# Final normalisation tail: reciprocal root moved into PSUM, a ScalarE copy for GpSimd, and output stores split over two queues

A Trainium2 kernel in raw Bass, reviewed for correctness before it was run.

## The reference

~~~python
import jax, jax.numpy as jnp
from jax import lax
import numpy as np
D_MODEL = 1024
BATCH = 1
SEQ = 512
DEPTH = 1
DEC_BATCH = 1
DEC_SEQ = 32
PAST_LEN = 512
CHUNK = 64
MIX_WIDTH = D_MODEL
WIDTH_A = MIX_WIDTH // 2
WIDTH_B = MIX_WIDTH - WIDTH_A
IN_COLS = 3 * WIDTH_A + 2 * WIDTH_B
CONV_A = 3
CONV_B = 31
N_KEYS = 128
N_EXPERTS = N_KEYS * N_KEYS
PEER_HEADS = 8
PEER_TOPK = 16
D_KEY = 128
PEER_BLOCK = 128
EPS = 1e-6
kernel_name = 'hymba_style_conv_hybrid_peer_stream_step'
def rmsnorm(x, g):
    xf = x.astype(jnp.float32)
    y = xf * lax.rsqrt(jnp.mean(xf * xf, axis=-1, keepdims=True) + EPS)
    return (y * g.astype(jnp.float32)).astype(x.dtype)
def layernorm(x, g, b):
    xf = x.astype(jnp.float32)
    mu = jnp.mean(xf, axis=-1, keepdims=True)
    xc = xf - mu
    y = xc * lax.rsqrt(jnp.mean(xc * xc, axis=-1, keepdims=True) + EPS)
    return (y * g.astype(jnp.float32) + b.astype(jnp.float32)).astype(x.dtype)
def causal_dwconv(hist, x, w):
    k = w.shape[0]
    xp = jnp.concatenate([hist.astype(x.dtype), x], axis=1)
    y = lax.conv_general_dilated(xp, w[:, None, :].astype(x.dtype), window_strides=(1,), padding='VALID',
                                 dimension_numbers=('NWC', 'WIO', 'NWC'), feature_group_count=x.shape[-1])
    return y, xp[:, -(k - 1):]
def token_mixers(xn, hist_a, hist_b, w_in, conv_a_w, conv_b_w, conv_b_b, conv_norm_g, conv_norm_b,
                 out_norm_a_g, out_norm_b_g, w_out):
    proj = jnp.einsum('bld,de->ble', xn, w_in)
    h_a, c_a, b_a, v_b, g_b = jnp.split(
        proj, [WIDTH_A, 2 * WIDTH_A, 3 * WIDTH_A, 3 * WIDTH_A + WIDTH_B], axis=-1)
    conv_out_a, new_a = causal_dwconv(hist_a, c_a * h_a, conv_a_w)
    y_a = rmsnorm(b_a * conv_out_a, out_norm_a_g)
    glu = v_b * jax.nn.sigmoid(g_b)
    conv_out_b, new_b = causal_dwconv(hist_b, glu, conv_b_w)
    z = jax.nn.silu(layernorm(conv_out_b + conv_b_b.astype(glu.dtype), conv_norm_g, conv_norm_b))
    y_b = rmsnorm(z, out_norm_b_g)
    y = jnp.einsum('ble,ed->bld', jnp.concatenate([y_a, y_b], axis=-1), w_out)
    return y, new_a, new_b
def peer_tokens(xt, w_q, sub_keys, u_experts, v_experts):
    q = jnp.einsum('td,de->te', xt, w_q).reshape(xt.shape[0], PEER_HEADS, 2, D_KEY)
    s = jnp.einsum('thpc,hpkc->thpk', q, sub_keys).astype(jnp.float32)
    s1, i1 = lax.top_k(s[:, :, 0], PEER_TOPK)
    s2, i2 = lax.top_k(s[:, :, 1], PEER_TOPK)
    cand = (s1[..., :, None] + s2[..., None, :]).reshape(xt.shape[0], PEER_HEADS, PEER_TOPK * PEER_TOPK)
    top_s, j = lax.top_k(cand, PEER_TOPK)
    e = (jnp.take_along_axis(i1, j // PEER_TOPK, axis=-1) * N_KEYS
         + jnp.take_along_axis(i2, j % PEER_TOPK, axis=-1))
    gate = jax.nn.softmax(top_s, axis=-1).astype(xt.dtype)
    u = jnp.take(u_experts, e, axis=0)
    v = jnp.take(v_experts, e, axis=0)
    act = jax.nn.gelu(jnp.einsum('td,thkd->thk', xt, u), approximate=False)
    return jnp.einsum('thk,thkd->td', gate * act, v)
def peer(xn, w_q, sub_keys, u_experts, v_experts):
    n, l, d = xn.shape
    t = n * l
    xt = xn.reshape(t, d)
    fn = lambda blk: peer_tokens(blk, w_q, sub_keys, u_experts, v_experts)
    if t % PEER_BLOCK == 0 and t > PEER_BLOCK:
        out = lax.map(fn, xt.reshape(t // PEER_BLOCK, PEER_BLOCK, d)).reshape(t, d)
    else:
        out = fn(xt)
    return out.reshape(n, l, d)
def trunk(x, hist_a, hist_b, norm_mix_g, w_in, conv_a_w, conv_b_w, conv_b_b, conv_norm_g, conv_norm_b,
          out_norm_a_g, out_norm_b_g, w_out, norm_ffn_g, w_q, sub_keys, u_experts, v_experts, final_norm_g):
    new_a, new_b = [], []
    for layer in range(DEPTH):
        y, ha, hb = token_mixers(rmsnorm(x, norm_mix_g[layer]), hist_a[layer], hist_b[layer], w_in[layer],
                                 conv_a_w[layer], conv_b_w[layer], conv_b_b[layer], conv_norm_g[layer],
                                 conv_norm_b[layer], out_norm_a_g[layer], out_norm_b_g[layer], w_out[layer])
        h = x + y
        x = h + peer(rmsnorm(h, norm_ffn_g[layer]), w_q[layer], sub_keys[layer], u_experts[layer], v_experts[layer])
        new_a.append(ha)
        new_b.append(hb)
    return rmsnorm(x, final_norm_g), jnp.stack(new_a), jnp.stack(new_b)
def setup_inputs(seed: int = 0) -> dict:
    key = jax.random.key(seed)
    ks = jax.random.split(key, 20)
    f32 = jnp.float32
    def nrm(k, shape, scale):
        return jax.random.normal(k, shape, f32) * scale
    def gain(k, shape):
        return 1.0 + 0.05 * jax.random.normal(k, shape, f32)
    return {
        'x_prompt': nrm(ks[0], (BATCH, SEQ, D_MODEL), 1.0),
        'x_sample': nrm(ks[1], (DEC_BATCH, DEC_SEQ, D_MODEL), 1.0),
        'cache_conv_a': nrm(ks[2], (DEPTH, DEC_BATCH, CONV_A - 1, WIDTH_A), 1.0),
        'cache_conv_b': nrm(ks[3], (DEPTH, DEC_BATCH, CONV_B - 1, WIDTH_B), 1.0),
        'norm_mix_g': gain(ks[4], (DEPTH, D_MODEL)),
        'w_in': nrm(ks[5], (DEPTH, D_MODEL, IN_COLS), D_MODEL ** -0.5),
        'conv_a_w': nrm(ks[6], (DEPTH, CONV_A, WIDTH_A), CONV_A ** -0.5),
        'conv_b_w': nrm(ks[7], (DEPTH, CONV_B, WIDTH_B), CONV_B ** -0.5),
        'conv_b_b': nrm(ks[8], (DEPTH, WIDTH_B), 0.02),
        'conv_norm_g': gain(ks[9], (DEPTH, WIDTH_B)),
        'conv_norm_b': nrm(ks[10], (DEPTH, WIDTH_B), 0.02),
        'out_norm_a_g': gain(ks[11], (DEPTH, WIDTH_A)),
        'out_norm_b_g': gain(ks[12], (DEPTH, WIDTH_B)),
        'w_out': nrm(ks[13], (DEPTH, MIX_WIDTH, D_MODEL), MIX_WIDTH ** -0.5),
        'norm_ffn_g': gain(ks[14], (DEPTH, D_MODEL)),
        'w_q': nrm(ks[15], (DEPTH, D_MODEL, PEER_HEADS * 2 * D_KEY), D_MODEL ** -0.5),
        'sub_keys': nrm(ks[16], (DEPTH, PEER_HEADS, 2, N_KEYS, D_KEY), D_KEY ** -0.5),
        'u_experts': nrm(ks[17], (DEPTH, N_EXPERTS, D_MODEL), D_MODEL ** -0.5),
        'v_experts': nrm(ks[18], (DEPTH, N_EXPERTS, D_MODEL), PEER_HEADS ** -0.5),
        'final_norm_g': gain(ks[19], (D_MODEL,)),
    }
def reference(x_prompt, x_sample, cache_conv_a, cache_conv_b, norm_mix_g, w_in, conv_a_w, conv_b_w, conv_b_b,
              conv_norm_g, conv_norm_b, out_norm_a_g, out_norm_b_g, w_out, norm_ffn_g, w_q, sub_keys,
              u_experts, v_experts, final_norm_g):
    zeros_a = jnp.zeros((DEPTH, x_prompt.shape[0], CONV_A - 1, WIDTH_A), x_prompt.dtype)
    zeros_b = jnp.zeros((DEPTH, x_prompt.shape[0], CONV_B - 1, WIDTH_B), x_prompt.dtype)
    y_prompt, conv_a_prompt, conv_b_prompt = trunk(
        x_prompt, zeros_a, zeros_b, norm_mix_g, w_in, conv_a_w, conv_b_w, conv_b_b, conv_norm_g, conv_norm_b,
        out_norm_a_g, out_norm_b_g, w_out, norm_ffn_g, w_q, sub_keys, u_experts, v_experts, final_norm_g)
    y_sample, conv_a_sample, conv_b_sample = trunk(
        x_sample, cache_conv_a, cache_conv_b, norm_mix_g, w_in, conv_a_w, conv_b_w, conv_b_b, conv_norm_g,
        conv_norm_b, out_norm_a_g, out_norm_b_g, w_out, norm_ffn_g, w_q, sub_keys, u_experts, v_experts,
        final_norm_g)
    return (y_prompt, y_sample, conv_a_prompt, conv_b_prompt, conv_a_sample, conv_b_sample)
_drawn_inputs = setup_inputs
def setup_inputs(seed=0):
    import zlib
    import numpy as np
    out = dict(_drawn_inputs(seed))
    spreads = {}
    factors = {'conv_norm_b': 3.316}
    for name, (base, spread) in spreads.items():
        noise = np.random.default_rng([zlib.crc32(name.encode()), seed]).standard_normal(out[name].shape)
        drawn = base * np.exp(spread * noise) if base else spread * noise
        out[name] = __import__('jax').numpy.asarray(drawn.astype(out[name].dtype))
    for name, factor in factors.items():
        out[name] = (out[name] * factor).astype(out[name].dtype)
    return out
~~~

## The kernel before

This version passed the check below.

Parts that the change does not touch are left out, as marked.

~~~python
from contextlib import ExitStack
import concourse.bass as bass
from concourse import mybir
F32 = mybir.dt.float32
F32R = mybir.dt.float32r
U32 = mybir.dt.uint32
I32 = mybir.dt.int32
F16 = mybir.dt.float16
ALU = mybir.AluOpType
ACT = mybir.ActivationFunctionType
AX_X = mybir.AxisListType.X
P = 128
D = 1024
KC = D // P
T_PROMPT, T_SAMPLE = 512, 32
T = T_PROMPT + T_SAMPLE
HALF = T // 2
WIDTH = 512
WC = WIDTH // P
TAPS_A, TAPS_B = 3, 31
HIST_A, HIST_B = TAPS_A - 1, TAPS_B - 1
PAD_A = 2 * HIST_A + T
PAD_B = 2 * HIST_B + T
HEADS, TOPK, NKEYS = 8, 16, 128
TILES = T // P
EPS = 1e-6
POOL_Y = 3
Y_PIECES = ((POOL_Y, 5), (0, 2), (5, 7), (2, POOL_Y), (7, KC))
POOL_SQ = 3
SQ_X = KC - POOL_SQ
SQ_H = SQ_X + 3 * WC
SQ_Y = SQ_H + KC + 2
XQ = 4
RING = 4
N_IN, N_OUT, N_Q = 5 * WC, KC, 2 * HEADS
N_U = NKEYS
N_V = NKEYS
GROUP = 16
GROUPS = N_V // GROUP
QUARTER = 4
QUARTERS = GROUP // QUARTER
GATE_PIECES = 3
OUTPUTS = 2 * KC
FIRST_OUT = N_IN
FIRST_Q = FIRST_OUT + N_OUT
FIRST_U = FIRST_Q + N_Q
FIRST_V = FIRST_U + N_U
N_UNITS = FIRST_V + N_V
GATE_UP = 2.0 ** 14
GATHERED = 160
DENSE = T - GATHERED
DHALF = DENSE // 2
TILE_AT = tuple(t * P for t in range(TILES))
DTILES = TILES - 1
PACKED = GATHERED - P
PACKED_AT = T - PACKED
PARTS = P // PACKED
PACKED_HEADS = HEADS // PARTS
GT = 32
GTS = DENSE // GT
BATCH = 4
BATCHES = GT // BATCH
U_BEFORE = 18
U_AFTER = N_U // RING - U_BEFORE - GTS
LOW_LAP = FIRST_V // RING
WHOLE = HEADS * TOPK
SLOTS = WHOLE + PACKED_HEADS * TOPK
GATE_ROWS = TILES * HEADS + PACKED_HEADS
ROWS_RING = 8
EARLY_HEADS = 2
DOTS_FIRST = (0, 2, 2, 2)
DOTS_DENSE = (8, 8) + 6 * (10,)
DOTS_PACKED = 8
DOTS_A_GROUP = 5
DOTS_EARLY = sum(DOTS_FIRST) + sum(DOTS_DENSE) + DOTS_PACKED
DOTS_BEFORE = DOTS_EARLY + GTS * DOTS_A_GROUP
FIRST_SUM, LAST_SUM = 3, N_V - 8
AHEAD = 3
MADE_AHEAD = AHEAD + 1
# ... lines 80 to 83 left out
FIRST_FETCH = FIRST_Q + 7
DOTS_AT = ((0, 0), (4, 0), (10, 6), (15, 14), (19, 22), (28, 22), (74, 82), (80, DOTS_EARLY),
# ... lines 86 to 95 left out
PARAMS = {}
N_PARAMS = 0
# ... lines 98 to 102 left out
CACHE_A = WC * 2 * HIST_A
N_CACHE = CACHE_A + WC * 2 * HIST_B
def build(nc, stream, x_t, params, sub_keys, u_rows, v_rows, final_g, y_t, y_rows, caches):
    gates_dram = nc.dram_tensor("gates_dram", (GTS, P, NKEYS, GT), F32, kind="Internal").ap()
    acts_dram = nc.dram_tensor("acts_dram", (N_U // 2, P, 2 * DENSE), F32, kind="Internal").ap()
    with ExitStack() as ctx:
        def sb_in(stack, name, shape, dt=F32):
            return stack.enter_context(nc.sbuf_tensor(name, shape, dt))
        def sb(name, shape, dt=F32):
            return sb_in(ctx, name, shape, dt)
        def sem(name):
            return ctx.enter_context(nc.semaphore(name))
# ... lines 115 to 207 left out
        ps_unit = ctx.enter_context(nc.psum_tensor("ps_unit", [P, 4, 512], F32))
        ps_misc = ctx.enter_context(nc.psum_tensor("ps_misc", [P, 4, 512], F32))
# ... lines 210 to 271 left out
        q_half_took = sem("q_half_took")
        x_swapped = sem("x_swapped")
        expert_made = sem("expert_made")
        row_in = [sem(f"row_in{s}") for s in range(ROWS_RING)]
        row_used = sem("row_used")
        gelu_made = sem("gelu_made")
        weight_made = sem("weight_made")
        gain_in = sem("gain_in")
        row_std_made = sem("row_std_made")
        row_sum_made = sem("row_sum_made")
        y_rows_made = sem("y_rows_made")
        y_rows_saved = sem("y_rows_saved")
        packed_copied = sem("packed_copied")
        sums_cleared = sem("sums_cleared")
        parts_in = sem("parts_in")
        dve_step = sem("dve_step")
        chunk_done = sem("chunk_done")
        late_took = sem("late_took")
        y_gained = sem("y_gained")
        y_made_pool = sem("y_made_pool")
        y_made = sem("y_made")
        y_saved = sem("y_saved")
        block = ctx.enter_context(nc.Block())
        def par_col(name, i, n=1):
            return par[:, PARAMS[name] + i:PARAMS[name] + i + n]
        def halves(ap):
            return ap.rearrange("p (a b) -> p a b", a=2)
        def half(ap, a):
            return ap[:, a * HALF:(a + 1) * HALF]
        def dhalf(ap, a):
            return ap[:, a * DHALF:(a + 1) * DHALF]
        def dense_psum(j):
            return ps_unit[:, j % 2, 0:DENSE]
        x_rows = ps_unit[:, 2:4, :].rearrange("p b n -> p (b n)")
        best_second = ps_misc[:, 3, 0:DTILES * TOPK].rearrange("p (t k) -> p t k", k=TOPK)
        rank = ps_misc[:, 3, 64:64 + 2 * DTILES * TOPK].bitcast(U32).rearrange("p (s t k) -> p s t k", s=2, k=TOPK)
        place = ps_misc[:, 3, 192:192 + TOPK]
        def by_slot(n, a, b):
            bank = ps_misc[:, 2 + n // 2].bitcast(F16)
            return bank[:, 512 * (n % 2) + a:512 * (n % 2) + b]
        def value_psum(k):
            return (ps_unit, ps_misc)[k // 4][:, k % 4, 0:DENSE]
        def wait_split(engine, lap, j, by_dve):
            if by_dve:
                engine.wait_ge(low_made, RING * (lap - LOW_LAP) + j + 1)
            else:
                engine.wait_ge(hi_made, RING * lap + j + 1)
                engine.wait_ge(lo_made, RING * lap + j + 1)
        def unit_psum(j):
            return ps_unit[:, 2 * (j % 2):2 * (j % 2) + 2, 0:HALF]
        def sum_psum(pair_of_banks):
            return ps_misc[:, 2 * pair_of_banks:2 * pair_of_banks + 2, 0:HALF]
        def tap_product(c, k):
            at = (k + TAPS_A * (c % 2)) * PAD_A
            return nrm[:].rearrange("p k t -> p (k t)")[:, at:at + HIST_A + T]
        tap_sums = [ps_misc[:, 2 * n:2 * n + 2, :].rearrange("p b n -> p (b n)")[:, 0:HIST_B + T] for n in range(2)]
        def out_psum(q):
            return sum_psum(q - 2) if q in (2, 3) else unit_psum(q)
        @block.sync
        def _(sp):
            def load(lap, j, by_dve=False):
                if not (isinstance(lap, int) and lap == 0):
                    wait_split(sp, lap - 1, j, by_dve)
                src = stream[bass.ds(RING * lap + j, 1)].rearrange("a p n -> p (a n)")
                sp.dma_start(raw[:, j, :], src).then_inc(raw_in[j], 16)
            def load_acts(quarter, s):
                for n in range(2):
                    sp.wait_ge(act_saved[n], 16 * (quarter + 1))
                acts = acts_dram[bass.ds(2 * quarter, 2)].rearrange("e p t -> p e t")
                sp.dma_start(acts_in[:, s], acts).then_inc(acts_back[s], 16)
            def load_gates(group, s, piece):
                part = slice(piece * GTS // GATE_PIECES, (piece + 1) * GTS // GATE_PIECES)
                g = gates_dram[part, :, bass.ds(GROUP * group, GROUP), :].rearrange("g p e t -> p g (e t)")
                sp.dma_start(gates_in[s][:, part].rearrange("p g e t -> p g (e t)"), g).then_inc(gates_back[s], 16)
            sp.dma_start(par[:], params).then_inc(params_in, 16)
            load(0, 0)
            for q in range(XQ):
                part = slice(q * KC // XQ, (q + 1) * KC // XQ)
                sp.dma_start(hid[:, part], x_t[:, part]).then_inc(x_in[q], 16)
            for j in range(1, RING):
                load(0, j)
            first_load = FIRST_V // RING - U_AFTER + 2
            with sp.Fori(1, first_load) as lap:
                for j in range(RING):
                    load(lap, j)
            sp.wait_ge(g_saved[0], 16 * ((GTS + 1) // 2))
            sp.wait_ge(g_saved[1], 16 * (GTS // 2))
            first_value = FIRST_V // RING
            for piece in range(GATE_PIECES):
# ... lines 361 to 366 left out
            for j in range(2):
                load(first_value + 1, j, True)
            sp.wait_ge(act_took, N_IN + N_Q + N_U)
            sp.dma_start(gain_rows[:], final_g).then_inc(gain_in, 16)
            def value_group(pair_lap, s, quarters=QUARTERS, gates_too=True):
                group = 2 * pair_lap + s
                for q in range(quarters):
                    sp.wait_ge(prod_made, GROUP * group + QUARTER * (q + 1))
                    load_acts(QUARTERS * group + q + 2, q % 2)
                    if q < GATE_PIECES and gates_too:
                        load_gates(group + 1, 1 - s, q)
                    for j in range(2, RING):
                        load(first_value + QUARTERS * group + q + 1, j, True)
                    for j in range(2):
                        load(first_value + QUARTERS * group + q + 2, j, True)
            with sp.Fori(0, GROUPS // 2 - 1) as pair_lap:
                value_group(pair_lap, 0)
                value_group(pair_lap, 1)
            value_group(GROUPS // 2 - 1, 0)
            value_group(GROUPS // 2 - 1, 1, QUARTERS - 2, gates_too=False)
            for j in range(2, RING):
                load(N_UNITS // RING - 1, j, True)
            sp.wait_ge(row_used, 2 * SLOTS)
            for g in range(PARTS):
                sp.dma_start(rows[0:PACKED, g, :], sums_x[g * PACKED:(g + 1) * PACKED, :]).then_inc(parts_in, 16)
            sp.wait_ge(y_rows_made, 1)
            sp.dma_start(y_rows[0:P], y_rows_sb[:]).then_inc(y_rows_saved, 16)
            sp.wait_ge(y_rows_made, 2)
            sp.dma_start(y_rows[P:GATHERED], rows[0:PACKED, PARTS, :]).then_inc(y_rows_saved, 16)
            sp.wait_ge(y_rows_saved, 32)
            sp.wait_ge(y_saved, 16 * 2 * len(Y_PIECES))
            sp.wait_ge(cache_saved, 16)
        @block.gpsimd
        def _(pool):
            nc.gpsimd.memset(ones[:], 1.0).then_inc(consts_made, 1)
            nc.gpsimd.memset(eps[:], EPS).then_inc(consts_made, 1)
            nc.gpsimd.iota(iota_i[:], [[1, P]], base=0, channel_multiplier=0).then_inc(iota_made, 1)
            nc.gpsimd.memset(ident[:], 0.0).then_inc(ident_made, 1)
            pool.wait_ge(ident_made, 1)
            nc.gpsimd.affine_select(out=ident[:], in_=ident[:], compare_op=ALU.not_equal, fill=1.0, base=0,
                                    pattern=[[-1, P]], channel_multiplier=1).then_inc(ident_made, 1)
            def split_low(lap, j):
                pool.wait_ge(raw_in[j], 16 * (lap + 1))
                pool.wait_ge(hi_made, RING * lap + j + 1)
                if not (isinstance(lap, int) and lap == 0):
                    pool.wait_ge(unit_done, RING * (lap - 1) + j + 1)
                nc.gpsimd.tensor_tensor(w_lo[:, j, :], raw[:, j, :], w_hi[:, j, :].bitcast(F32),
                                        ALU.subtract).then_inc(lo_made, 1)
            steps = [0]
            def step(ins):
                ins.then_inc(pool_step, 1)
                steps[0] += 1
                pool.wait_ge(pool_step, steps[0])
            def times(out, a, b):
                return nc.gpsimd.tensor_tensor(out, a, b, ALU.mult)
# ... lines 422 to 425 left out
            for k in range(KC - POOL_SQ, KC):
                pool.wait_ge(x_in[k * XQ // KC], 16)
                times(sq[:, k], hid[:, k], hid[:, k]).then_inc(x_sq_made, 1)
            split_low(0, 1)
            for u in range(N_IN):
                if u == 0:
                    split_low(0, 2)
                    split_low(0, 3)
                    pool.wait_ge(rstd_made, 1)
                elif 1 < u < N_IN - 1:
                    split_low((u + 2) // RING, (u + 2) % RING)
                if u == 2:
                    step(times(rstd_2, rstd[:], rstd[:]))
                c, part = (u - 2 * WC) // 3, (u - 2 * WC) % 3
                pool.wait_ge(act_took, u + 1)
                if u == 0:
                    continue
                if u < 2 * WC:
                    times(proj[:, u], proj[:, u], rstd[:]).then_inc(in_scaled, 1)
                    continue
                h, cc, b = (proj[:, 2 * WC + 3 * c + n] for n in range(3))
                if part == 1:
                    step(times(h, h, rstd_2))
                    pool.wait_ge(pads_ready, 1)
                    times(pad_a[:, c, HIST_A:HIST_A + T_PROMPT], h[:, 0:T_PROMPT], cc[:, 0:T_PROMPT])
                    times(pad_a[:, c, 2 * HIST_A + T_PROMPT:PAD_A], h[:, T_PROMPT:T],
                          cc[:, T_PROMPT:T]).then_inc(pad_a_made, 1)
                if part == 2:
                    times(b, b, rstd[:]).then_inc(pool_step, 1)
                    pool.wait_ge(taps_made, c + 1)
                    taps = [tap_product(c, k) for k in range(TAPS_A)]
                    plus(taps[0], taps[0], taps[1]).then_inc(pool_step, 1)
                    steps[0] += 2
                    pool.wait_ge(pool_step, steps[0])
                    plus(h[:, 0:T_PROMPT], taps[0][:, 0:T_PROMPT], taps[2][:, 0:T_PROMPT])
                    step(plus(h[:, T_PROMPT:T], taps[0][:, HIST_A + T_PROMPT:], taps[2][:, HIST_A + T_PROMPT:]))
                    times(h, h, b).then_inc(ya_made, 1)
            def fetch(n):
                table, s = (u_rows, n) if n < SLOTS else (v_rows, value_slot(n - SLOTS))
                if n == 0:
                    pool.wait_ge(rows_turned, 2)
                if n <= WHOLE and n % TOPK == 0:
                    pool.wait_ge(expert_made, n // TOPK + 1)
                if n >= ROWS_RING:
                    pool.wait_ge(row_used, n - ROWS_RING + 1)
                nc.gpsimd.indirect_dma_start(
                    out=rows[:, n % ROWS_RING, :], out_offset=None, in_=table,
# ... lines 473 to 475 left out
            for u in range(N_IN + 1, FIRST_U):
# ... lines 477 to 479 left out
                if u == FIRST_Q + 2:
                    for a in range(2):
                        if a == 1:
                            split_low(u // RING, u % RING)
                        for k in range(1, KC, 2):
                            pool.wait_ge(mov_hi_made, (2 + a) * KC + k + 1)
                            pool.wait_ge(nrm_made, a * KC + k + 1)
                            nc.gpsimd.tensor_tensor(half(mov_lo[:, k], a), half(nrm[:, k], a),
                                                    half(mov_hi[:, k], a).bitcast(F32),
                                                    ALU.subtract).then_inc(low_odd_made, 1)
                else:
                    split_low(u // RING, u % RING)
                if u == FIRST_OUT + RING:
                    for c in range(1, WC):
                        pool.wait_ge(sq_made, SQ_X + 2 * WC + c + 1)
                        ins = plus(sq[:, 0], sq[:, 0], sq[:, c])
                        if c < WC - 1:
                            step(ins)
                    ins.then_inc(silu_added, 1)
            for u in range(FIRST_U, RING * LOW_LAP):
                split_low(u // RING, u % RING)
                while fetched < fetched_by(u):
                    fetch(fetched)
                    fetched += 1
            for n in range(fetched, 2 * SLOTS):
                fetch(n)
            pool.wait_ge(y_gained, POOL_Y)
            for a in range(2):
                pool.wait_ge(rstd_made, 7 + a)
                for k in range(POOL_Y):
                    times(dhalf(y_sb[:, k], a), dhalf(y_sb[:, k], a), dhalf(rstd[:], a)).then_inc(y_made_pool, 1)
        @block.tensor
        def _(pe):
            def unit(lap, j, hi, lo, chunk_ready=None):
                u = RING * lap + j
                pe.wait_ge(hi_made, u + 1)
                pe.wait_ge(lo_made, u + 1)
                out = unit_psum(j)
                for k in range(KC):
                    if chunk_ready:
                        chunk_ready(k)
                    for n, (w, m) in enumerate(((w_hi, hi), (w_hi, lo), (w_lo, hi))):
                        for a in range(2):
                            last = nc.tensor.matmul(out[:, a, :], w[:, j, k * P:(k + 1) * P],
                                                    m[:, k, a * HALF:(a + 1) * HALF],
                                                    start=(k == 0 and n == 0), stop=(k == KC - 1 and n == 2))
                last.then_inc(unit_done, 1)
            def channel_sum(src, ks, chunks, to, n_sq=None):
                for k in ks:
                    if n_sq is not None:
# ... lines 530 to 566 left out
            def out_unit(group, n):
# ... lines 568 to 572 left out
                for o in range(2):
# ... lines 574 to 576 left out
                    elif q > 3:
                        pe.wait_ge(dve_took, q - 3 if q < 6 else q - 1)
                    out = out_psum(q)
                    for k in range(WC):
# ... lines 581 to 583 left out
                        for m, (w, mov) in enumerate(((w_hi, mov_hi), (w_hi, mov_lo), (w_lo, mov_hi))):
                            for a in range(2):
                                at = (WC * o + k) * P
                                last = nc.tensor.matmul(out[:, a, :], w[:, j, at:at + P],
                                                        mov[:, WC * group + k, a * HALF:(a + 1) * HALF],
                                                        start=(k == 0 and m == 0), stop=(k == WC - 1 and m == 2))
                    last.then_inc(unit_done if o else out_half_done, 1)
            pe.wait_ge(conv_b_made, WC)
            channel_sum(lambda c: proj[:, 2 * c], range(WC), WC, 0)
# ... lines 593 to 608 left out
            for a in range(2):
                for o in range(2):
                    if a == 0:
                        pe.wait_ge(dve_took, OUTPUTS - 3 + o)
                    for k in range(WC):
                        for m, (w, mov) in enumerate(((w_hi, mov_hi), (w_hi, mov_lo), (w_lo, mov_hi))):
                            at = (WC * o + k) * P
                            last = nc.tensor.matmul(unit_psum(o)[:, a, :], w[:, RING - 1, at:at + P],
                                                    half(mov[:, WC + k], a),
                                                    start=(k == 0 and m == 0), stop=(k == WC - 1 and m == 2))
                    last.then_inc(unit_done if a and o else late_out_done, 1)
            total(sq, 2, (sq_made, SQ_H + KC), 0, (0,))
            total(sq, 3, (sq_made, SQ_H + KC + 2), 0, (1,))
# ... lines 622 to 665 left out
            def q_unit(n):
# ... lines 667 to 669 left out
                for a in range(2):
# ... lines 671 to 676 left out
                    for k in range(KC):
                        for m, (w, mov) in enumerate(((w_hi, mov_hi), (w_hi, mov_lo), (w_lo, mov_hi))):
                            last = nc.tensor.matmul(ps_unit[:, a, 0:HALF], w[:, u % RING, k * P:(k + 1) * P],
                                                    half(mov[:, k], a), start=(k == 0 and m == 0),
                                                    stop=(k == KC - 1 and m == 2))
                    last.then_inc(unit_done if a else q_half_done, 1)
            for n in range(2, RING):
                q_unit(n)
# ... lines 685 to 797 left out
        def _(act):
# ... lines 799 to 807 left out
            def root(n, to, scale):
                act.wait_ge(sum_done, n)
                nc.scalar.activation(halves(std[:]), sum_psum(to), ACT.Sqrt, bias=eps[:], scale=scale).then_inc(std_made, 1)
            split_high(0, 0)
            act.wait_ge(params_in, 16)
            for k in range(KC):
                act.wait_ge(x_in[k * XQ // KC], 16)
                nc.scalar.activation(mov_hi[:, k], hid[:, k], ACT.Copy,
                                     scale=par_col("mix_g", k)).then_inc(mov_hi_made, 1)
            split_high(0, 1)
            for k in range(KC - POOL_SQ):
# ... lines 819 to 835 left out
            def group_high(c, src, gain):
                nc.scalar.activation(mov_hi[:, c], src, ACT.Copy, scale=gain).then_inc(mov_hi_made, 1)
            for u in range(N_IN):
                c, part = (u - 2 * WC) // 3, (u - 2 * WC) % 3
# ... lines 840 to 863 left out
            split_high(first_out, 3)
            act.wait_ge(rstd_made, 2)
            root(4, 0, 1.0 / WIDTH)
            act.wait_ge(cache_made, 1)
            act.dma_start(caches, cache_out[:]).then_inc(cache_saved, 16)
            for c in range(WC):
                act.wait_ge(scaled_b, c + 1)
                nc.scalar.activation(proj[:, 2 * c + 1], proj[:, 2 * c], ACT.Silu, bias=par_col("conv_norm_b", c),
                                     scale=par_col("conv_norm_g", c)).then_inc(silu_made, 1)
            split_high(first_out + 1, 0)
            for c in range(WC):
# ... lines 875 to 878 left out
            split_high(first_out + 1, 1)
            act.wait_ge(rstd_made, 3)
            root(5, 1, 1.0 / WIDTH)
            split_high(first_out + 1, 2)
# ... lines 883 to 889 left out
            for a in range(2):
                for n in (KC - 2, KC - 1):
                    act.wait_ge(hid_made, n + 2 * a + 1)
                    nc.scalar.activation(half(sq[:, n], a), half(hid[:, n], a), ACT.Square).then_inc(sq_made, 1)
            act.wait_ge(rstd_made, 4)
            for a in range(2):
                act.wait_ge(sum_done, 6 + a)
                nc.scalar.activation(half(std[:], a), sum_psum(0)[:, a, :], ACT.Sqrt, bias=eps[:],
                                     scale=1.0 / D).then_inc(std_made, 1)
            for a in range(2):
                if a == 1:
                    split_high(FIRST_Q // RING, 2)
                for k in range(KC):
                    act.wait_ge(nrm_made, a * KC + k + 1)
                    nc.scalar.activation(half(mov_hi[:, k], a), half(nrm[:, k], a), ACT.Copy).then_inc(mov_hi_made, 1)
            def take_scores(head):
                act.wait_ge(scores_done, head + 1)
                nc.scalar.activation(scores_g[head // 4][:, head % 4], ps_misc[:, 1, 2 * NKEYS:4 * NKEYS],
                                     ACT.Copy).then_inc(scores_g_took, 1)
                for bank, t0, t1 in ((0, 0, 2), (1, 2, DTILES)):
                    last = nc.scalar.activation(
# ... lines 911 to 913 left out
            def q_unit(n):
# ... lines 915 to 919 left out
                act.wait_ge(q_half_done, n - 1)
                nc.scalar.activation(q_ring[:, n % RING, 0:HALF], ps_unit[:, 0, 0:HALF], ACT.Copy).then_inc(q_half_took, 1)
                act.wait_ge(unit_done, FIRST_Q + n + 1)
                nc.scalar.activation(q_ring[:, n % RING, HALF:T], ps_unit[:, 1, 0:HALF], ACT.Copy).then_inc(act_took, 1)
            tokens = nrm[:, :, PACKED_AT:T].unsqueeze(2).broadcast_to([P, KC, PARTS, PACKED])
            nc.scalar.activation(x_copies[:], tokens, ACT.Copy).then_inc(packed_copied, 1)
            act.wait_ge(mov_lo_made, 3 * KC)
            act.wait_ge(low_odd_made, KC)
            act.dma_start(keys[:], sub_keys).then_inc(keys_in, 16)
            for n in range(N_Q):
                q_unit(n)
                if n == 1:
                    act.wait_ge(act_took, N_IN + 2)
                    for m, dst in enumerate((x_rows, x_rows_x[:])):
                        act.wait_ge(rows_turned, m + 1)
                        nc.scalar.activation(dst.rearrange("p (b n) -> p b n", b=2), ps_misc[:, 2 * m:2 * m + 2, :],
                                             ACT.Copy).then_inc(rows_in_made, 1)
                if n >= 2 and n % 2 == 0:
                    take_scores(n // 2 - 1)
# ... lines 939 to 953 left out
            for u in range(RING):
                u_unit(0, u, first=True)
                if u == 0:
                    take_scores(HEADS - 1)
                    nc.scalar.activation(scores_x[:].rearrange("p h n -> p (h n)"), ps_misc[:, 2, :],
                                         ACT.Copy).then_inc(scores_g_took, 1)
            for lap in range(1, U_BEFORE - 1):
                for j in range(RING):
# ... lines 962 to 966 left out
            def take_gates(tg, s, b):
                act.wait_ge(g_done, BATCHES * tg + b + 1)
                nc.scalar.activation(gates[:, s, :, BATCH * b:BATCH * (b + 1)].rearrange("p i t -> p t i"),
                                     ps_misc[:, b % 2, :].rearrange("p (t i) -> p t i", t=BATCH),
                                     ACT.Copy, scale=1.0 / GATE_UP).then_inc(g_took, 1)
            def gate_group(tg):
                s = tg % 2
# ... lines 974 to 984 left out
            def product_high(v):
                act.wait_ge(prod_made, v + 1)
                if v >= RING:
                    act.wait_ge(unit_done, FIRST_V + v - RING + 1)
                nc.scalar.activation(prod_hi[:, v % RING], prod[:, v % 2], ACT.Copy).then_inc(prod_hi_made, 1)
            def sums_begun():
                act.wait_ge(rows_turned, 3)
                act.wait_ge(x_swapped, 1)
                nc.scalar.activation(sums[:].rearrange("p (b n) -> p b n", b=2), ps_misc[:, 0:2, :],
                                     ACT.Copy).then_inc(rows_in_made, 1)
                act.wait_ge(rows_turned, 4)
                act.wait_ge(sums_cleared, 1)
                nc.scalar.activation(sums_x[P - PACKED:P].rearrange("p (b n) -> p b n", b=2), ps_misc[P - PACKED:P, 2:4, :],
                                     ACT.Copy).then_inc(rows_in_made, 1)
            for lap in range(N_U // RING - U_AFTER, N_U // RING):
                for j in range(RING):
# ... lines 1001 to 1012 left out
                if v == LAST_SUM + 2:
                    act.wait_ge(row_sum_made, 1)
                    nc.scalar.activation(row_std[:, 0:1], row_sum[:, 0:1], ACT.Sqrt, bias=eps[:],
                                         scale=1.0 / D).then_inc(row_std_made, 1)
                if v == LAST_SUM + 5:
                    act.wait_ge(row_sum_made, 2)
                    nc.scalar.activation(row_std[0:PACKED, 1:2], row_sum[0:PACKED, 1:2], ACT.Sqrt, bias=eps[0:PACKED],
                                         scale=1.0 / D).then_inc(row_std_made, 1)
            for k in range(KC - 1):
                act.wait_ge(dve_took, OUTPUTS + k + 1)
                nc.scalar.activation(sq_f[:, k], hid[:, k, 0:DENSE], ACT.Square).then_inc(sq_made, 1)
                if k < POOL_Y:
                    nc.scalar.activation(y_sb[:, k], hid[:, k, 0:DENSE], ACT.Copy,
                                         scale=par_col("final_g", k)).then_inc(y_gained, 1)
            for a in range(2):
                act.wait_ge(late_took, a + 1)
                nc.scalar.activation(dhalf(sq_f[:, KC - 1], a), dhalf(hid[:, KC - 1], a), ACT.Square).then_inc(sq_made, 1)
                act.wait_ge(sum_done, 8 + a)
                nc.scalar.activation(dhalf(std[:], a), ps_unit[:, 2 + a, 0:DHALF], ACT.Sqrt, bias=eps[:],
                                     scale=1.0 / D).then_inc(std_made, 1)
            for a in range(2):
                for k0, k1 in Y_PIECES:
                    if k0 < POOL_Y:
                        act.wait_ge(y_made_pool, POOL_Y * a + k1)
                    else:
                        act.wait_ge(y_made, (KC - POOL_Y) * a + k1 - POOL_Y)
                    act.dma_start(y_t[:, k0:k1, a * DHALF:(a + 1) * DHALF],
                                  y_sb[:, k0:k1, a * DHALF:(a + 1) * DHALF]).then_inc(y_saved, 16)
        @block.vector
        def _(dve):
            count = {"n": 0, "loop": 0}
            def step(ins):
                ins.then_inc(dve_step, 1)
                count["n"] += 1
            def settle():
                dve.wait_ge(dve_step, count["n"] + count["loop"])
            def settle_for_max():
                settle()
                dve.sem_inc(dve_step, 1)
                count["n"] += 1
            def mov_low(n0, k, src, gain):
                dve.wait_ge(mov_hi_made, n0 + 1)
                nc.vector.scalar_tensor_tensor(out=mov_lo[:, k], in0=src, scalar=gain, in1=mov_hi[:, k].bitcast(F32),
                                               op0=ALU.mult, op1=ALU.subtract).then_inc(mov_lo_made, 1)
            def add_square(squares, k, n_sq=None):
                if n_sq:
                    dve.wait_ge(sq_made, n_sq)
                settle()
                ins = nc.vector.tensor_tensor(squares[:, 0], squares[:, 0], squares[:, k], ALU.add)
                if k == KC - 2:
                    ins.then_inc(sq_added, 1)
                else:
                    step(ins)
            def reciprocal(n, out):
                dve.wait_ge(std_made, n)
                nc.vector.reciprocal(out, std[:]).then_inc(rstd_made, 1)
            dve.wait_ge(params_in, 16)
            nc.vector.memset(pad_a[:, :, 0:HIST_A], 0.0)
# ... lines 1071 to 1110 left out
            for c in range(WC):
                if c == 0:
                    dve.wait_ge(act_took, 1)
                    dve.wait_ge(rstd_made, 1)
                    step(nc.vector.tensor_tensor(proj[:, 0], proj[:, 0], rstd[:], ALU.mult))
                    settle()
# ... lines 1117 to 1162 left out
            reciprocal(2, rstd[:])
            dve.wait_ge(rstd_made, 2)
            dve.wait_ge(centred, WC)
            for c in range(WC):
                nc.vector.tensor_tensor(proj[:, 2 * c], proj[:, 2 * c], rstd[:], ALU.mult).then_inc(scaled_b, 1)
            reciprocal(3, rstd_a)
            dve.wait_ge(rstd_made, 3)
            for q in range(KC - 2):
                add_output(q, rstd_a)
# ... lines 1172 to 1175 left out
            reciprocal(4, rstd_b)
            dve.wait_ge(rstd_made, 4)
            settle()
            for q in range(KC, OUTPUTS - 2):
# ... lines 1180 to 1204 left out
            for a in range(2):
                dve.wait_ge(std_made, 5 + a)
                nc.vector.reciprocal(half(rstd[:], a), half(std[:], a)).then_inc(rstd_made, 1)
                dve.wait_ge(rstd_made, 5 + a)
                for k in range(KC):
                    nc.vector.scalar_tensor_tensor(out=half(nrm[:, k], a), in0=half(hid[:, k], a),
# ... lines 1211 to 1224 left out
            LOWEST = -3.0e38
# ... lines 1226 to 1474 left out
                    ins.then_inc(sq_added, 1)
                else:
                    step(ins)
            dve.wait_ge(unit_done, N_UNITS - RING)
            step(nc.vector.tensor_tensor(hid[:, KC - 1, 0:DENSE], hid[:, KC - 1, 0:DENSE], value_psum(KC - 1), ALU.add))
            for k in range(KC - 1):
                dve.wait_ge(chunk_done, k + 1)
                nc.vector.tensor_tensor(hid[:, k, 0:DENSE], hid[:, k, 0:DENSE], value_psum(k),
                                        ALU.add).then_inc(dve_took, 1)
                if k > 1:
                    add_last_square(k - 1)
            add_last_square(KC - 2)
            settle()
            for a in range(2):
                dve.wait_ge(chunk_done, KC + a)
                nc.vector.tensor_tensor(dhalf(hid[:, KC - 1], a), dhalf(hid[:, KC - 1], a),
                                        ps_unit[:, a, 0:DHALF], ALU.add).then_inc(late_took, 1)
            dve.wait_ge(dve_took, OUTPUTS + KC - 1)
            dve.wait_ge(late_took, 2)
            for a in range(2):
                dve.wait_ge(std_made, 7 + a)
                nc.vector.reciprocal(dhalf(rstd[:], a), dhalf(std[:], a)).then_inc(rstd_made, 1)
                dve.wait_ge(rstd_made, 7 + a)
                for k in range(POOL_Y, KC):
                    nc.vector.scalar_tensor_tensor(out=dhalf(y_sb[:, k], a), in0=dhalf(hid[:, k], a),
                                                   scalar=par_col("final_g", k), in1=dhalf(rstd[:], a),
                                                   op0=ALU.mult, op1=ALU.mult).then_inc(y_made, 1)
def kernel(x_prompt, x_sample, cache_conv_a, cache_conv_b, norm_mix_g, w_in, conv_a_w, conv_b_w, conv_b_b,
           conv_norm_g, conv_norm_b, out_norm_a_g, out_norm_b_g, w_out, norm_ffn_g, w_q, sub_keys, u_experts,
           v_experts, final_norm_g):
    import numpy as np
    import concourse.bacc as bacc
    from concourse.bass_utils import run_bass_kernel_spmd
    def columns(w):
        w = np.asarray(w).reshape(KC, P, -1, P)
        return w.transpose(2, 1, 0, 3).reshape(-1, P, KC * P)
    def per_channel(a, chunks):
        a = np.asarray(a).reshape(chunks, P, -1)
        return a.transpose(1, 0, 2).reshape(P, -1)
    w_in_units = columns(w_in[0])
    order = [n * WC + c for c in range(WC) for n in (3, 4)] + [n * WC + c for c in range(WC) for n in (0, 1, 2)]
    u = np.asarray(u_experts[0]).reshape(NKEYS, P, KC, P).transpose(0, 3, 2, 1).reshape(N_U, P, KC * P)
    v = np.asarray(v_experts[0]).reshape(N_V, P, D)
    w_out_units = np.asarray(w_out[0]).reshape(2, WC, P, KC // 2, 2, P).transpose(0, 3, 2, 4, 1, 5)
    w_out_units = w_out_units.reshape(N_OUT, P, KC * P)
    stream = np.concatenate([w_in_units[order], w_out_units, columns(w_q[0]), u, v])
    x = np.concatenate([np.asarray(x_prompt[0]), np.asarray(x_sample[0])])
# ... lines 1522 to 1534 left out
    ins = [nc.dram_tensor(name, a.shape, mybir.dt.from_np(a.dtype), kind="ExternalInput").ap()
           for name, a in arrays.items()]
    y_t = nc.dram_tensor("y_t", (P, KC, DENSE), F32, kind="ExternalOutput").ap()
    y_rows = nc.dram_tensor("y_rows", (GATHERED, D), F32, kind="ExternalOutput").ap()
    caches = nc.dram_tensor("caches", (P, N_CACHE), F32, kind="ExternalOutput").ap()
# ... lines 1540 to 1548 left out
~~~

## The change

The last RMSNorm multiplies ran on VectorE and GpSimd at once, both reading the reciprocal root from SBUF, so VectorE's two-SBUF-input instructions contended with GpSimd for the shared port. The reciprocal now goes to two free PSUM banks, one per half of the dense tokens, and VectorE multiplies from there. ScalarE copies each half to the SBUF `rstd` for GpSimd and signals `rstd_copied`. The stores of the first half move to the sync queue, so that ScalarE issues only those of the second.

~~~diff
--- before.py
+++ after.py
@@ -289,8 +289,9 @@
         late_took = sem("late_took")
         y_gained = sem("y_gained")
         y_made_pool = sem("y_made_pool")
         y_made = sem("y_made")
+        rstd_copied = sem("rstd_copied")
         y_saved = sem("y_saved")
         block = ctx.enter_context(nc.Block())
         def par_col(name, i, n=1):
             return par[:, PARAMS[name] + i:PARAMS[name] + i + n]
@@ -326,8 +327,18 @@
             return nrm[:].rearrange("p k t -> p (k t)")[:, at:at + HIST_A + T]
         tap_sums = [ps_misc[:, 2 * n:2 * n + 2, :].rearrange("p b n -> p (b n)")[:, 0:HIST_B + T] for n in range(2)]
         def out_psum(q):
             return sum_psum(q - 2) if q in (2, 3) else unit_psum(q)
+        def last_rstd(a):
+            return ps_misc[:, a, 0:DHALF]
+        def store_half(engine, a):
+            for k0, k1 in Y_PIECES:
+                if k0 < POOL_Y:
+                    engine.wait_ge(y_made_pool, POOL_Y * a + k1)
+                else:
+                    engine.wait_ge(y_made, (KC - POOL_Y) * a + k1 - POOL_Y)
+                engine.dma_start(y_t[:, k0:k1, a * DHALF:(a + 1) * DHALF],
+                                 y_sb[:, k0:k1, a * DHALF:(a + 1) * DHALF]).then_inc(y_saved, 16)
         @block.sync
         def _(sp):
             def load(lap, j, by_dve=False):
                 if not (isinstance(lap, int) and lap == 0):
@@ -392,8 +403,9 @@
             sp.wait_ge(y_rows_made, 1)
             sp.dma_start(y_rows[0:P], y_rows_sb[:]).then_inc(y_rows_saved, 16)
             sp.wait_ge(y_rows_made, 2)
             sp.dma_start(y_rows[P:GATHERED], rows[0:PACKED, PARTS, :]).then_inc(y_rows_saved, 16)
+            store_half(sp, 0)
             sp.wait_ge(y_rows_saved, 32)
             sp.wait_ge(y_saved, 16 * 2 * len(Y_PIECES))
             sp.wait_ge(cache_saved, 16)
         @block.gpsimd
@@ -504,9 +516,9 @@
             for n in range(fetched, 2 * SLOTS):
                 fetch(n)
             pool.wait_ge(y_gained, POOL_Y)
             for a in range(2):
-                pool.wait_ge(rstd_made, 7 + a)
+                pool.wait_ge(rstd_copied, a + 1)
                 for k in range(POOL_Y):
                     times(dhalf(y_sb[:, k], a), dhalf(y_sb[:, k], a), dhalf(rstd[:], a)).then_inc(y_made_pool, 1)
         @block.tensor
         def _(pe):
@@ -1030,15 +1042,11 @@
                 act.wait_ge(sum_done, 8 + a)
                 nc.scalar.activation(dhalf(std[:], a), ps_unit[:, 2 + a, 0:DHALF], ACT.Sqrt, bias=eps[:],
                                      scale=1.0 / D).then_inc(std_made, 1)
             for a in range(2):
-                for k0, k1 in Y_PIECES:
-                    if k0 < POOL_Y:
-                        act.wait_ge(y_made_pool, POOL_Y * a + k1)
-                    else:
-                        act.wait_ge(y_made, (KC - POOL_Y) * a + k1 - POOL_Y)
-                    act.dma_start(y_t[:, k0:k1, a * DHALF:(a + 1) * DHALF],
-                                  y_sb[:, k0:k1, a * DHALF:(a + 1) * DHALF]).then_inc(y_saved, 16)
+                act.wait_ge(rstd_made, 7 + a)
+                nc.scalar.activation(dhalf(rstd[:], a), last_rstd(a), ACT.Copy).then_inc(rstd_copied, 1)
+            store_half(act, 1)
         @block.vector
         def _(dve):
             count = {"n": 0, "loop": 0}
             def step(ins):
@@ -1492,13 +1500,14 @@
             dve.wait_ge(dve_took, OUTPUTS + KC - 1)
             dve.wait_ge(late_took, 2)
             for a in range(2):
                 dve.wait_ge(std_made, 7 + a)
-                nc.vector.reciprocal(dhalf(rstd[:], a), dhalf(std[:], a)).then_inc(rstd_made, 1)
-                dve.wait_ge(rstd_made, 7 + a)
+                nc.vector.reciprocal(last_rstd(a), dhalf(std[:], a)).then_inc(rstd_made, 1)
+            dve.wait_ge(rstd_made, 8)
+            for a in range(2):
                 for k in range(POOL_Y, KC):
                     nc.vector.scalar_tensor_tensor(out=dhalf(y_sb[:, k], a), in0=dhalf(hid[:, k], a),
-                                                   scalar=par_col("final_g", k), in1=dhalf(rstd[:], a),
+                                                   scalar=par_col("final_g", k), in1=last_rstd(a),
                                                    op0=ALU.mult, op1=ALU.mult).then_inc(y_made, 1)
 def kernel(x_prompt, x_sample, cache_conv_a, cache_conv_b, norm_mix_g, w_in, conv_a_w, conv_b_w, conv_b_b,
            conv_norm_g, conv_norm_b, out_norm_a_g, out_norm_b_g, w_out, norm_ffn_g, w_q, sub_keys, u_experts,
            v_experts, final_norm_g):
~~~

## The check

The check is the build for the chip, then a run in the instruction-level simulator with its race detector on. The run must end, and the outputs must be finite and agree with the reference within bounds. The ways it can end:

A. it passes
B. a data race: two accesses to the same memory (SBUF, PSUM or DRAM) that nothing orders, a PSUM bank conflict among them
C. a semaphore race: a wait that different increments can meet, or an increment or clear that is not ordered with a wait and can change what the wait sees
D. deadlock or hang: instructions wait on each other for ever, whether the build finds the cycle, the simulator stops, or the run times out
E. NaN or inf turns up in an output or on the way
F. wrong values: finite, but they differ from the reference by more than the check allows
G. a read of memory that was never written or still holds another tile's data, or an access out of bounds
H. the build refuses the kernel: no space, an operand or instruction that the hardware rules do not allow, or a check of the builder such as low-precision accumulation
I. the chip stops the program with an error

## The review, before the run

**PSUM banks under `last_rstd`.** `DENSE` is 544 - 160 = 384 and `DHALF` is 192, so each half is 768 bytes inside one bank: `ps_misc` bank 0 for a=0, bank 1 for a=1. These banks held `value_psum(4)` and `value_psum(5)`.
- TensorE's writes there are closed by `dve.wait_ge(chunk_done, k + 1)`.
- VectorE's own reads are closed by `dve.wait_ge(dve_took, OUTPUTS + KC - 1)`, which is 23 of 16 + 7 increments.
- The late part of chunk 7 uses `ps_unit` banks 0 and 1, and the final sums use `ps_unit` banks 2 and 3. Nothing visible still writes `ps_misc` banks 0 or 1.

**Write to read.** Each reciprocal increments `rstd_made` to 7, then 8. ScalarE waits for `7 + a` before it reads bank a. VectorE waits for 8 before its first multiply. The second reciprocal writes bank 1 while ScalarE may be reading bank 0, and the separate banks keep those apart.

**Read beside read, the least trusted place.** ScalarE's copy of bank a and VectorE's five multiplies from bank a both follow the reciprocal. No wait orders them against each other, since VectorE never waits for `rstd_copied`.
- The Trainium skill's PSUM page says that a ScalarE read and a VectorE read of one bank and quadrant collide on the chip when simultaneous.
- ScalarE's copy of bank 0 can start when its second `Sqrt` is done, about (172 + 192) / 1.2 = 303 ns. VectorE must first run the second reciprocal, at least (58 + 192) / 0.96 = 260 ns, and then wait on its own semaphore. The first multiply therefore falls just after the copy, by a thin margin.
- The copy of bank 1 runs while VectorE is in bank 0 for five instructions, well over 1 µs.
- As data, two reads do not race. A detector that demands order between any two engines in a bank would object. One that needs a write, or real overlap in time, would not.

**SBUF `rstd`.** ScalarE now writes it.
- VectorE's last reads were the `nrm` multiplies, and ScalarE waited for those through `nrm_made`. GpSimd's older reads precede VectorE's later rewrites of `rstd`, so `rstd_made` carries that order to ScalarE.
- GpSimd waits for `rstd_copied` at `a + 1`. ScalarE writing half 1 while GpSimd reads half 0 touches disjoint columns.

**Deadlock.** ScalarE issues both `Sqrt` instructions before either copy, so VectorE's `std_made` waits of 7 and 8 are met first. Then come VectorE, ScalarE's copy, GpSimd and the stores. SP reaches `store_half(sp, 0)` after `y_rows_made` 2. That depends on row statistics whose `Sqrt` steps ScalarE issues at `LAST_SUM + 2` and `LAST_SUM + 5` (122 and 125), inside the value loop and before this tail. No cycle is found.

**Store counts.** For a=0 the pieces wait for `y_made` 2, 4, 5 and `y_made_pool` 2, 3. For a=1 they wait for `y_made` 7, 9, 10 and `y_made_pool` 5, 6. VectorE gives 10 and GpSimd 6. `y_saved` receives 5 × 16 from each queue, and its only wait is for 160, the full total, so mixed queues cannot satisfy it early. The two halves of `y_t` are disjoint.

**Operands.** The reciprocal writes fp32 to PSUM, which is legal. Each multiply has one PSUM tensor input, while `hid` and the `par` scalar are in SBUF. GpSimd touches only SBUF. All 192 columns of each half are written on 128 partitions before any read.

**Numerics.** The values are the same fp32 reciprocals, and the Copy is fp32 to fp32. One added semaphore is unlikely to exhaust the supply.

The unordered pair of reads is the only suspicion not closed by a wait. The layout otherwise keeps every write in a bank ordered against other engines. A wait on `rstd_copied` before VectorE's multiplies would close it at little cost.

A 0.58, B 0.34, C 0.02, D 0.02, E 0.01, F 0.01, G 0.01, H 0.01, I 0.00

Forecast: A.

## The result

The version failed with a data race.

~~~text
PsumBankConflict: PSUM bank conflict (core 0): DVE READ(ps_misc) and the earlier Activation READ(ps_misc) both use PSUM bank 4, partitions 0-31, and nothing orders them: the earlier instruction is Activation instruction #914 and engine DVE is only synchronized with Activation instructions through #913. Two engines may not access one 2048-byte PSUM bank within the same 32-partition quadrant at the same time, reads included and whether or not their bytes overlap (here partitions 0-127 on Activation and 0-127 on DVE): the bank is one single-ported RAM per partition and the hardware does not arbitrate. On trn2 the NEFF runs to completion and NRT reports TRAINIUM_NC_ERROR_TYPE_PSUM_COLLISION (NRT_EXEC_COMPLETED_WITH_ERR, code 1004), a colliding read can return corrupted data and a colliding Activation or DVE write is mostly dropped; measured for every pairing of a PE write, an Activation read or write and a DVE read or write in one block, clean across quadrants and across banks. Order the two with a semaphore wait, or put them on different banks. (neuron-cc's scheduler fences such pairs, in a pass concourse does not run; Tile serializes the accesses to each PSUM bank.)
Prior Instruction I-8587 : ACT Activation wait:S[rstd_made]>=7 out=[dt.float32@rstd_set:[[544, 128], [1, 192]]] in=[dt.float32@ps_misc_set:[[2048, 128], [1, 192]], 0, 1, 0] func=ActivationFunctionType.Copy  update:S[rstd_copied]++1
Current Instruction I-12819 : DVE TensorScalarPtr wait:S[rstd_made]>=8 out=[dt.float32@y_sb_set+1152:[[3072, 128], [1, 192]]] in=[dt.float32@hid_set+1632:[[4352, 128], [1, 192]], dt.float32@par_set+19:[[308, 128], [1, 1]], dt.float32@ps_misc_set:[[2048, 128], [1, 192]]] op0=AluOpType.mult reverse0=False op1=AluOpType.mult reverse1=False apply_transpose=False is_tensor_scalar_addr=False is_scalar_tensor_tensor=True is_tensor_tensor_scan=False negate_second_output=False  update:S[y_made]++1
~~~

## The repair

A later version passed the same check. Against the failing version:

~~~diff
--- before.py
+++ after.py
@@ -1498,18 +1498,19 @@
                 nc.vector.tensor_tensor(dhalf(hid[:, KC - 1], a), dhalf(hid[:, KC - 1], a),
                                         ps_unit[:, a, 0:DHALF], ALU.add).then_inc(late_took, 1)
             dve.wait_ge(dve_took, OUTPUTS + KC - 1)
             dve.wait_ge(late_took, 2)
             for a in range(2):
                 dve.wait_ge(std_made, 7 + a)
                 nc.vector.reciprocal(last_rstd(a), dhalf(std[:], a)).then_inc(rstd_made, 1)
             dve.wait_ge(rstd_made, 8)
             for a in range(2):
+                dve.wait_ge(rstd_copied, a + 1)
                 for k in range(POOL_Y, KC):
                     nc.vector.scalar_tensor_tensor(out=dhalf(y_sb[:, k], a), in0=dhalf(hid[:, k], a),
                                                    scalar=par_col("final_g", k), in1=last_rstd(a),
                                                    op0=ALU.mult, op1=ALU.mult).then_inc(y_made, 1)
 def kernel(x_prompt, x_sample, cache_conv_a, cache_conv_b, norm_mix_g, w_in, conv_a_w, conv_b_w, conv_b_b,
            conv_norm_g, conv_norm_b, out_norm_a_g, out_norm_b_g, w_out, norm_ffn_g, w_q, sub_keys, u_experts,
            v_experts, final_norm_g):
     import numpy as np
     import concourse.bacc as bacc
~~~

## Why

**The fault.** The change gives the banks of `last_rstd(a)`, which is `ps_misc[:, a, 0:DHALF]`, two readers on different engines. No wait orders those readers.

ScalarE reads each bank in `nc.scalar.activation(dhalf(rstd[:], a), last_rstd(a), ACT.Copy).then_inc(rstd_copied, 1)`. VectorE reads the same bank five times, as `in1=last_rstd(a)` in its multiplies. Both sides follow the reciprocal through `rstd_made`. That orders each reader after the writer, but not one reader against the other.

**How the message comes about.** ScalarE's order is the Square and Sqrt of half 0, the Square and Sqrt of half 1, the copy of half 0, then the copy of half 1. The last ScalarE increment VectorE waits for is `std_made` 8, from `dve.wait_ge(std_made, 7 + a)` with a=1. The Sqrt of half 1 makes that increment. The next ScalarE instruction is the copy of half 0. This fits the text "engine DVE is only synchronized with Activation instructions through #913", with the copy as #914.

VectorE's next wait, `dve.wait_ge(rstd_made, 8)`, counts VectorE's own reciprocals, so it tells VectorE nothing about ScalarE. `rstd_copied` is awaited only by `pool.wait_ge(rstd_copied, a + 1)`.

The offsets name the trip. `y_sb_set+1152` is 3 × 384 and `hid_set+1632` is 3 × 544, so this is k=3 with no half offset. It is VectorE's first multiply of half 0. Bank 4 agrees with `ps_misc` bank 0, since `ps_unit` is declared just before it with four banks.

In the version before, VectorE and GpSimd both read the reciprocal from SBUF `rstd`, where two reads need no order. In PSUM the bank itself is the shared resource, so two reads on different engines do need one.

**The same gap for half 1.** The copy of half 1 and VectorE's multiplies of half 1 both read `ps_misc` bank 1. By the code they are equally unordered. The report names only the pair in bank 0.

**The repair.** It is one line, `dve.wait_ge(rstd_copied, a + 1)`, inside the multiply loop and before the reads of each half. `rstd_copied` rises once per copy, on the copy itself. A value of 1 therefore means the read of bank 0 has completed, and 2 means the read of bank 1 has. ScalarE does not touch either bank afterwards, so both pairs are closed. While VectorE multiplies from bank 0, ScalarE may still copy bank 1, which is a different bank.

This is a cure and not a silencing: the semaphore imposes a real order on the two engines. It adds no cycle. The copies wait for `rstd_made` 7 and 8, and both increments come from reciprocals that stand before the new wait in VectorE's code. The later version passed the same check.

Nothing else is in the repair. The split stores, the SBUF copy for GpSimd and the place of the reciprocals all stay, so none of them fails this check once the wait is there.

**Not settled.** The message speaks of missing order, so it does not show whether the two reads overlapped in simulated time. It is not run whether `dve.wait_ge(rstd_made, 8)` could now go. What the new wait costs in time is not shown either.

## On a chip

It can do harm on a chip if the reads overlap in time: the Trainium skill's PSUM page reports that a ScalarE read with a VectorE read of one bank and quadrant raised the collision error on 20 of 20 executes with overlapping streams, and that colliding readers mostly get wrong data. The tool message names status 1004 and says that a colliding read can return corrupted data. Whether these two short reads would overlap in this kernel is not run.

## The review in hindsight

The review found the cause and still forecast A, with 0.34 on B. It named the pair of reads as the least trusted place, cited the skill's rule that such reads collide, saw that "VectorE never waits for `rstd_copied`", and proposed the wait that became the repair.

The weak step is the reliance on "The first multiply therefore falls just after the copy, by a thin margin." An estimate of durations stood in for an order, and no run shows whether the estimate holds. The later sentence "As data, two reads do not race" is true of the bytes, but under the rule cited above it the bank is what is shared and reads against reads count. It then left open which kind of detector would run and bet on the lenient kind.

The code settled the question of order without timing. The last ScalarE event VectorE waits for is `std_made` 8, and both copies come after it in ScalarE's code. The review itself called the pair the only suspicion not closed by a wait, and the check lists a PSUM bank conflict among accesses that nothing orders, so the two together pointed to B.

## What to carry to other kernels

When an operand moves from SBUF to PSUM, list every engine that touches the bank, reads included, and find a wait for each pair on different engines. Two readers that both wait for the writer are not thereby ordered with each other. To check a pair, find the last increment from the other engine that this engine waits for, directly or through a third engine, and see whether the access comes before or after it in that engine's code. An access after it is not ordered by it; for one before it, check also that the increment implies that the access has completed. Estimated durations are not an order.
